# A change to a kernel

A Trainium2 kernel in raw Bass. Each change is traced through the code before it is run; then its result is given, and at the end why.

## The inputs

From the reference program:

~~~python
D_MODEL = 1024
BATCH = 1
SEQ = 128
DEPTH = 2
DEC_BATCH = 1
DEC_SEQ = 512
PAST_LEN = 128
GRID_W = 64
N_EVEN = (DEPTH + 1) // 2
N_ODD = DEPTH // 2
HA_HEADS = 4
HA_DK = 128
HA_DV = 128
HA_W = HA_HEADS * HA_DK
CHUNK = 32
MLA_HEADS = 8
MLA_DN = 64
MLA_DR = 32
MLA_DV = 64
MLA_Q_RANK = 384
MLA_KV_RANK = 256
ROPE_BASE = 10000.0
Q_BLOCK = 128
AB_IN = 5 * HA_W + MLA_Q_RANK + MLA_KV_RANK + MLA_DR
AB_OUT = HA_HEADS * HA_DV + MLA_HEADS * MLA_DV
AB_SPLITS = (HA_W, 2 * HA_W, 3 * HA_W, 4 * HA_W, 5 * HA_W, 5 * HA_W + MLA_Q_RANK, 5 * HA_W + MLA_Q_RANK + MLA_KV_RANK)
SC_W = 512
SC_K = 3
CF_W = 512
CF_K = 31
CD_IN = 3 * SC_W + 2 * CF_W
CD_OUT = SC_W + CF_W
CD_SPLITS = (SC_W, 2 * SC_W, 3 * SC_W, 3 * SC_W + CF_W)
N_GROUPS = 4
EXP_PER_GROUP = 8
N_EXPERTS = N_GROUPS * EXP_PER_GROUP
EXP_FF = 128
TOP_K = 2
ALPHA = (2.0 * DEPTH) ** 0.25
BETA = (8.0 * DEPTH) ** -0.25
LN_EPS = 1e-5
RMS_EPS = 1e-6
F32 = jnp.float32
~~~

The reference program's inputs, by name, type and shape:

~~~text
x_prompt: float32 [1, 128, 1024]
x_sample: float32 [1, 512, 1024]
state_hgrn_fwd: float32 [1, 1, 4, 128, 128]
state_hgrn_bwd: float32 [1, 1, 4, 128, 128]
cache_mla_ckv: float32 [1, 1, 128, 256]
cache_mla_krope: float32 [1, 1, 128, 32]
c: float32 [1, 1024]
c_ctx: float32 [1024]
mod_w: float32 [2, 1024, 6144]
mod_b: float32 [2, 6144]
ln_g: float32 [2, 2, 1024]
ln_b: float32 [2, 2, 1024]
ab_w_in: float32 [1, 1024, 3232]
ab_w_out: float32 [1, 1024, 1024]
hgrn_lb_logits: float32 [2, 2, 512]
hgrn_norm_g: float32 [1, 128]
mla_q_norm_g: float32 [1, 384]
mla_w_uq: float32 [1, 384, 768]
mla_kv_norm_g: float32 [1, 256]
mla_w_ukv: float32 [1, 256, 1024]
cd_w_in: float32 [1, 1024, 2560]
cd_w_out: float32 [1, 1024, 1024]
sc_conv_w: float32 [1, 3, 512]
cf_conv_w: float32 [1, 31, 512]
cf_conv_b: float32 [1, 512]
cf_ln_g: float32 [1, 512]
cf_ln_b: float32 [1, 512]
moe_w_group: float32 [2, 1024, 4]
moe_w_expert: float32 [2, 1024, 32]
moe_w_gate: float32 [2, 32, 1024, 128]
moe_w_up: float32 [2, 32, 1024, 128]
moe_w_down: float32 [2, 32, 128, 1024]
~~~

## The kernel

This version passes the check below. Parts that the changes do not touch are left out, as marked.

~~~python
import concourse.bass as bass
from concourse import mybir
from contextlib import ExitStack
import numpy as np
D = 1024
KD = D // 128
NT = 5
NLAT = 512
NTOK = 640
CH = 32
HA, DK = 4, 128
MH, DN, DR, DV = 8, 64, 32, 64
QR, KVR = 384, 256
AB_IN = 5 * 512 + QR + KVR + DR
# ... lines 15 to 20 left out
CXW = 15 + 512 + 15 + 128 + 15
COW = 656
NOROW = 8192.0
SL = 64
# ... lines 25 to 32 left out
NFIRST = 131
COFF = {}
_at = 0
for _n, _w in CONST_COLS:
# ... lines 37 to 42 stand in the diff
        a, b = COFF[name]
        c[rows, a:b] = value
# ... lines 45 to 64 left out
    put("cos", slice(None), np.tile(np.cos(ang), (4, 1)))
# ... lines 66 to 77 left out
FIRST_MODS = [("mod", 0), ("mod", 1), ("modb", 0), ("mod", 2), ("modb", 1), ("mod", 3), ("modb", 2), ("modb", 3)]
# ... lines 79 to 99 left out
CD_ORDER = (3, 4, 1, 2, 0)
CD_BEHIND = {(0, 1): [("mean",)], (0, 2): [("var", 0), ("var", 1)]}
TAP_ROUNDS = (7, 4, 2)
# ... lines 103 to 117 stand in the diff
                    g.append(("xT", 0, 1))
# ... lines 119 to 143 left out
            for c in range(2):
                for j in range(4):
                    g.append(("hq", c, j))
                    if (c, j) == (0, 0):
                        g.append(("o", 3, 4))
# ... lines 149 to 167 stand in the diff
            slot = name[1]
            continue
        where[name] = (slot, used[slot])
        used[slot] += 1
        slot = (slot + 1) % 4
    return where
def build(nc, A, O):
# ... lines 175 to 178 left out
    GROUP = psum_groups()
    FILL = fill_groups()
    ctx = ExitStack()
    with ctx:
        def sb(name, shape, dt=f32):
            return ctx.enter_context(nc.sbuf_tensor(name, shape, dt))
        def sem(name):
            return ctx.enter_context(nc.semaphore(name))
        C = sb("consts", [128, NCONST])
        X = sb("x_tm", [128, NT, D])
        HT = sb("h_cm", [128, KD, NTOK])
        OT = sb("mix_cm", [128, KD, NTOK])
        W = sb("weights", [128, 3 * 4096])
        GR = sb("gate_rows", [128, 2048])
        LNR = sb("ln_rows", [128, 2, 1024])
        Z = sb("scratch", [128, 15360])
# ... lines 195 to 198 left out
        VC = sb("vectors_cm", [128, 44])
        CW = sb("taps_cm", [128, 124])
        LBT = sb("lower_bound", [128, 3, 8])
# ... lines 202 to 227 left out
        PS = ctx.enter_context(nc.psum_tensor("ps", [128, 4, 1024], f32))
# ... lines 229 to 231 left out
        ident = const("ident")
        HD = nc.dram_tensor("h_rows", [NTOK, D], f32).ap()
        PARTD = nc.dram_tensor("mod_part_rows", [2, 4, 4, 2, D], f32).ap()
        MODD = nc.dram_tensor("mod_rows", [2, 4, 2, D], f32).ap()
        YD = nc.dram_tensor("expert_rows", [2 * NTOK, D], f32).ap()
        slot_full = [sem(f"slot_full{i}") for i in range(4)]
        slot_free = [sem(f"slot_free{i}") for i in range(4)]
# ... lines 239 to 245 stand in the diff
        rms_sd, norm_ready, cq_turned = sem("rms_sd"), sem("norm_ready"), sem("cq_turned")
# ... lines 247 to 251 left out
        hs_full, h_masked = sem("hs_full"), sem("h_masked")
        hk_full, h_turned = sem("hk_full"), sem("h_turned")
# ... lines 254 to 256 left out
        o_sd, o_ready = sem("o_sd"), sem("o_ready")
# ... lines 258 to 261 left out
        d_hst = [sem(f"d_hst{i}") for i in range(2)]
        d_wr = sem("d_wr")
        rt_hot, d_lnb, wr_folded, rows_ready = sem("rt_hot"), sem("d_lnb"), sem("wr_folded"), sem("rows_ready")
        rt_exp_in, rt_exp, rt_mask, rt_ready = sem("rt_exp_in"), sem("rt_exp"), sem("rt_mask"), sem("rt_ready")
        d_y = [sem(f"d_y{t}") for t in range(NT)]
        pair_diag, b_scaled, mod_folded, h_half, row_mean, row_var = (sem("pair_diag"), sem("b_scaled"), sem("mod_folded"), sem("h_half"),
# ... lines 268 to 287 stand in the diff
            return PS[:, GROUP[name][0], :]
        def open_group(pe, *name):
            if name in FILL:
                at_least(pe, fill_free, FILL[name])
                return
            slot, uses = GROUP[name]
            at_least(pe, slot_free[slot], uses)
        def close_group(ins, *name):
            ins.then_inc(fill_full if name in FILL else slot_full[GROUP[name][0]], 1)
        def filled(eng, *name):
            if name in FILL:
                eng.wait_ge(fill_full, FILL[name] + 1)
            else:
                eng.wait_ge(slot_full[GROUP[name][0]], GROUP[name][1] + 1)
        def release(ins, *name):
            ins.then_inc(fill_free if name in FILL else slot_free[GROUP[name][0]], 1)
        def emptied(eng, *name):
            if name in FILL:
                eng.wait_ge(fill_free, FILL[name] + 1)
            else:
                eng.wait_ge(slot_free[GROUP[name][0]], GROUP[name][1] + 1)
# ... lines 309 to 316 left out
        def at_least(eng, which, value):
            if not isinstance(value, int) or value > 0:
                eng.wait_ge(which, value)
        V1, V2, V3 = GR[0:96, 0:128], GR[0:44, 128:256], GR[0:124, 256:384]
        def z(a, n):
            return Z[:, a:a + n]
        CQ = z(0, 3360).rearrange("p (t c) -> p t c", t=NT)
# ... lines 324 to 333 left out
        OTF = OT[:, :, :].rearrange("p a b -> p (a b)")
# ... lines 335 to 338 left out
        HQ = z(0, 2560).rearrange("p (h t) -> p h t", h=4)
# ... lines 340 to 342 left out
        HO = z(12800, 2560).rearrange("p (t c) -> p t c", t=NT)
        HTF = HT[:, :, :].rearrange("p a b -> p (a b)")
# ... lines 345 to 400 left out
        GATE_ROW, NORM_ROWS = GR[0:1, :], GR[32:33, :]
# ... lines 402 to 406 left out
        CXP = z(2560, 4 * CXW).rearrange("p (j t) -> p j t", j=4)
        UP = z(5300, 4 * CXW).rearrange("p (j t) -> p j t", j=4)
# ... lines 409 to 417 left out
        def slot3(s):
            return W[:, 4096 * s:4096 * (s + 1)] if s < 3 else (OTF[:, 0:4096] if s == 3 else XF[:, 0:4096])
        def col_chunk(w, a, b):
            return w.rearrange("(k p) n -> p k n", p=128)[:, :, a:b]
        WITEM = {}
        items = []
        in_slot = [None, None, None, None, ("rows",)]
        words_in = [0, 0, 0, 0, 0]
# ... lines 426 to 432 stand in the diff
            parts = [(slot3(s)[:, 0:4096].rearrange("p (k n) -> p k n", k=8), col_chunk(A["mod_w"][l], c * 512, c * 512 + 512))]
            item(("mod", l, c), s, ("mod", l, c), parts)
        def proj_item(name, s, last, w, a, b):
            n = b - a
            item(name, s, last, [(slot3(s)[:, 0:8 * n].rearrange("p (k n) -> p k n", k=8), col_chunk(w, a, b))])
# ... lines 438 to 450 stand in the diff
            mod_item(l, c, 4 if a % 2 else 1)
# ... lines 452 to 472 left out
        def rows_stored(l, c):
# ... lines 474 to 484 stand in the diff
        def expert_down(p, i):
# ... lines 486 to 496 stand in the diff
            def store_row(l, c):
# ... lines 498 to 515 left out
            def load_folds(l):
                for g in range(2):
                    for i in range(2):
                        sp.dma_start(MR[16 * g + 8 * i:16 * g + 8 * i + 8, 0, 0:128],
                                     MODD[l, 1 + i, g].rearrange("(r p) -> r p", p=128)).then_inc(d_mod, 16)
            def load_item(n):
                it = WITEM[items[n]]
# ... lines 523 to 529 stand in the diff
                wg = A["moe_w_gate"][l].rearrange("e (p k) f -> e p (k f)", k=KD)
                wu = A["moe_w_up"][l].rearrange("e (p k) f -> e p (k f)", k=KD)
                if isinstance(e, int):
                    g, u, dn = wg[e], wu[e], A["moe_w_down"][l, e]
                else:
                    g = wg[bass.ds(e, 1)].rearrange("e p c -> (e p) c")
                    u = wu[bass.ds(e, 1)].rearrange("e p c -> (e p) c")
                    dn = A["moe_w_down"][l][bass.ds(e, 1)].rearrange("e f d -> (e f) d")
                sp.dma_start(expert_gu(p, i)[:, 0:1024], g).then_inc(first, 16)
                sp.dma_start(expert_gu(p, i)[:, 1024:2048], u).then_inc(first, 16)
                sp.dma_start(expert_down(p, i), dn).then_inc(second, 16)
            for l in range(2):
# ... lines 542 to 547 stand in the diff
                    if items[n] == ("mod",) + ATTN_MODS[15]:
# ... lines 549 to 553 left out
                    if items[n] == ("wo", 0, 1):
                        sp.wait_ge(h_mul, 12)
                        sp.wait_ge(d_mod, MOD_DMAS)
# ... lines 557 to 565 stand in the diff
# ... lines 566 to 575 left out
                if l == 0:
# ... lines 577 to 580 left out
# ... lines 581 to 587 stand in the diff
                for u in range(NP0):
# ... lines 589 to 599 stand in the diff
                        for u in range(4):
# ... lines 601 to 607 stand in the diff
# ... lines 608 to 614 left out
        def _(pool):
# ... lines 616 to 621 left out
            pool.dma_start(V2[19:23, :], A["cf_conv_b"][0].rearrange("(k p) -> k p", p=128)).then_inc(d_vec, 16)
            pool.dma_start(V2[23:27, :], A["cf_ln_g"][0].rearrange("(k p) -> k p", p=128)).then_inc(d_vec, 16)
# ... lines 624 to 630 stand in the diff
            pool.dma_start(CC[:, KVR:288], A["cache_mla_krope"][0, 0]).then_inc(d_cache, 16)
# ... lines 632 to 657 left out
            for l in range(2):
# ... lines 659 to 691 left out
                def second_norm_rows():
                    pool.wait_ge(x_ready, 10 * l + 5)
                    filled(pool, "xT", 1, 2)
                    pool.dma_start(LNR[:, 0, :], A["ln_g"][l, 1].partition_broadcast(128)).then_inc(d_lnb, 16)
                    pool.dma_start(LNR[:, 1, :], A["ln_b"][l, 1].partition_broadcast(128)).then_inc(d_lnb, 16)
# ... lines 697 to 712 stand in the diff
# ... lines 713 to 715 left out
                    if u < NP0 - 2:
# ... lines 717 to 726 stand in the diff
                    with pool.Fori(0, quads) as j:
# ... lines 728 to 742 stand in the diff
                pool.wait_ge(m["g0"], quads * 16 + (4 * NP0 + 16))
                pool.wait_ge(m["g1"], quads * 16 + (4 * NP0 + 16))
# ... lines 745 to 755 left out
        def _(act):
# ... lines 757 to 766 left out
                    ins = A_(HT[:, k, t * 128:t * 128 + 128], ps("xT", 0, t)[:, k * 128:k * 128 + 128], ACT.Identity,
                             bias=MC[:, 0, 0, k, g:g + 1], scale=MC[:, 0, 1, k, g:g + 1])
# ... lines 769 to 794 left out
            def h_evac1(t):
                g = 0 if t < 4 else 1
                filled(act, "xT", 1, t)
                for k in range(KD if t < 4 else 4):
# ... lines 799 to 806 stand in the diff
            for t in range(NT):
                filled(act, "cq", t)
                release(A_(CQ[:, t, :], ps("cq", t)[:, 0:672], ACT.Copy), "cq", t)
# ... lines 810 to 942 left out
            for i in range(20):
# ... lines 944 to 957 left out
                if u == 3 and n:
# ... lines 959 to 968 stand in the diff
# ... lines 969 to 972 left out
                A_(X[:, t, :], ZT[:, b, :], ACT.Identity, bias=NB[:, t:t + 1], scale=RSD[:, t, 1:2]).then_inc(ln_normed, 1)
# ... lines 974 to 980 stand in the diff
# ... lines 981 to 1008 left out
                            src = ps("cd", c, j)
# ... lines 1010 to 1046 left out
                def turned(n0, u):
# ... lines 1048 to 1054 stand in the diff
                        at_least(act, m["hid"], n0 + (u - 1))
                        A_(SG[:, u % 2, :], pair_bank(u)[:, 0:128], ACT.Silu).then_inc(m["sg"], 1)
# ... lines 1057 to 1071 stand in the diff
                        release(A_(dst[:, h, :], ps(kind, l, h), ACT.Copy), kind, l, h)
# ... lines 1073 to 1090 left out
        def _(dve):
# ... lines 1092 to 1119 left out
                src = ps("modb", l, c)[:, 0:8].rearrange("p (k g) -> p k g", g=2)
# ... lines 1121 to 1130 left out
                    ins = V.tensor_scalar(HT[:, k, t * 128:t * 128 + 128], ps("xT", 0, t)[:, k * 128:k * 128 + 128],
                                          MC[:, 0, 1, k, g:g + 1], MC[:, 0, 0, k, g:g + 1], ALU.mult, ALU.add)
# ... lines 1133 to 1154 left out
            chain(V.reciprocal(LBS[:, 2, :], LBS[:, 2, :]))
# ... lines 1156 to 1162 stand in the diff
            chain(ins)
# ... lines 1164 to 1445 left out
            for l in range(2):
# ... lines 1447 to 1454 stand in the diff
                dve.wait_ge(d_g1, 16 * (l + 1))
# ... lines 1456 to 1618 left out
                def extra_blocks():
                    chain(V.tensor_tensor(XI[:, 0:32], XE[:, 0:32], NXB[:, 1:33], ALU.add))
                    chain(V.tensor_tensor(RS[:, 8, 0:NEXTRA // 4], XI[:, 31:32].to_broadcast([128, NEXTRA // 4]), const("quads"), ALU.is_gt))
                    chain(V.tensor_reduce(RS[:, 7, 0:1], RS[:, 8, 0:NEXTRA // 4], AX.X, ALU.add))
                    chain(V.tensor_copy(RI[:, :], RS[:, 7, 0:1]))
                    chain(V.tensor_tensor(EXW, XI[:, 0:32].unsqueeze(1).to_broadcast([128, NEXTRA, NE]),
                                          const("iota")[:, 0:NEXTRA].unsqueeze(2).to_broadcast([128, NEXTRA, NE]), ALU.is_le))
                    chain(V.tensor_reduce(EXF, EXW, AX.X, ALU.add))
                    V.tensor_scalar(EXI[:, :], EXF, float(NE - 1), None, ALU.min).then_inc(rt_ready, 1)
# ... lines 1628 to 1641 left out
                def pairs(n0, s0, count):
                    turned(n0, 0)
                    for u in range(count):
                        dve.wait_ge(m["sg"], n0 + (u + 1))
                        at_least(dve, m["ht"], n0 + (u - 1))
                        V.tensor_tensor(HID[:, u % 2, :], pair_bank(u)[:, 128:256], SG[:, u % 2, :], ALU.mult).then_inc(m["hid"], 1)
                        dve.wait_ge(m["ht"], n0 + (u + 1))
                        at_least(dve, m["down"], n0 + (u - 1))
                        V.tensor_copy(HIDT[:, u % 2, :], pair_bank(u)[:, 256:384]).then_inc(m["hc"], 1)
                        if u + 1 < count:
                            turned(n0, u + 1)
# ... lines 1653 to 1662 stand in the diff
# ... lines 1663 to 1681 left out
                    release(V.tensor_tensor(ZT[:, b, :], ps("ys", l, t), R5[:, g, :], ALU.mult), "ys", l, t)
# ... lines 1683 to 1706 left out
                        ins = V.tensor_scalar(HT[:, k, 512:640], ps("xT", 1, 4)[:, k * 128:k * 128 + 128],
                                              MC[:, 1, 1, k, 1:2], MC[:, 1, 0, k, 1:2], ALU.mult, ALU.add)
# ... lines 1709 to 1718 left out
        def _(pe):
# ... lines 1720 to 1729 left out
            def mod_turn(l, c):
# ... lines 1731 to 1733 left out
                    ins = T.matmul(ps("modb", l, c)[:, 2 * b:2 * b + 2], MR[:, c % 2, b * 128:b * 128 + 128],
                                   const("sel"), start=True, stop=True)
                close_group(ins, "modb", l, c)
# ... lines 1737 to 1743 stand in the diff
                    ins = T.transpose(ps("xT", 0, t)[:, k * 128:k * 128 + 128], X[:, t, k * 128:k * 128 + 128], ident)
# ... lines 1745 to 1769 left out
                        ins = T.matmul(ps("ys", l, t)[:, c], pair_diagonal(k * NT + t), YB[k][:, t, c],
                                       start=(k == 0), stop=(k == 1))
# ... lines 1772 to 1776 left out
                    ins = T.transpose(ps("xT", 1, t)[:, k * 128:k * 128 + 128], X[:, t, k * 128:k * 128 + 128], ident)
                close_group(ins, "xT", 1, t)
            def broadcast_row(kind, l, h, ones, row):
                open_group(pe, kind, l, h)
                for b in range(2):
# ... lines 1782 to 1793 stand in the diff
            def project_cm(name, w, col):
                open_group(pe, *name)
                for a, b in ((0, 512), (512, 640)):
                    if b == 640 and name[0] == "cd":
                        emptied(pe, "xT", 1, 4)
                        pe.wait_ge(h_half, NT + 1)
                    for k in range(KD):
                        ins = T.matmul(ps(*name)[:, a:b], w[:, k, col:col + 128], HT[:, k, a:b],
                                       start=(k == 0), stop=(k == KD - 1))
                close_group(ins, *name)
            def project_tm(name, src, t, parts, between=None):
                open_group(pe, *name)
                for at, w in parts:
                    if at and between is not None:
                        between(ins)
                    for k in range(KD):
                        ins = T.matmul(ps(*name)[:, at:at + w.shape[2]], src[:, k, t * 128:t * 128 + 128], w[:, k, :],
                                       start=(k == 0), stop=(k == KD - 1))
                close_group(ins, *name)
            def first_out(w0, w1):
                open_group(pe, "y", 1, 0)
                for half in range(2):
                    for at, w in ((0, w0), (512, w1)):
                        for k in range(4 * half, 4 * half + 4):
                            if at == 0:
                                pe.wait_ge(cd_out if half else cd_out_v, k % 4 + 1)
                            ins = T.matmul(ps("y", 1, 0)[:, at:at + 512], OT[:, k, 0:128], w[:, k, :], start=(k == 0), stop=(k == KD - 1))
# ... lines 1821 to 1827 stand in the diff
            v = ps("vec")
            T.matmul(v[:, 192:288], V1[:, :], C[0:96, 0:96], start=True, stop=True)
# ... lines 1830 to 1839 stand in the diff
            def value_rows(kb):
# ... lines 1841 to 1844 left out
                for r in range(2):
# ... lines 1846 to 1858 stand in the diff
# ... lines 1859 to 2034 left out
            def filler(piece):
# ... lines 2036 to 2056 left out
                else:
# ... lines 2058 to 2060 left out
                    for k in range(KD):
# ... lines 2062 to 2067 stand in the diff
                if i < 19:
# ... lines 2069 to 2071 left out
                if i < 19:
# ... lines 2073 to 2092 stand in the diff
                    for t in range(4):
# ... lines 2094 to 2097 left out
                                for j in range(4)][-1]
# ... lines 2099 to 2105 stand in the diff
                                    open_group(pe, *name)
# ... lines 2107 to 2131 left out
                for kind, t in OUT_ORDER:
                    if (kind, t) in IN_LAST_TILE:
# ... lines 2134 to 2143 stand in the diff
                        if l == 1 and t == 2:
# ... lines 2145 to 2214 left out
                def down(n0, u, at_pair):
# ... lines 2216 to 2223 left out
                    ins.then_inc(m["down"], 1)
                def main_turn(u):
# ... lines 2226 to 2241 stand in the diff
                with pe.If(quads > 0):
# ... lines 2243 to 2249 stand in the diff
                        for u in range(2):
                            pe.wait_ge(m[f"xw{u}"], j * 64 + 64)
# ... lines 2252 to 2278 left out
def kernel(**inputs):
# ... lines 2280 to 2282 left out
    arrays, A, O = {}, {}, {}
# ... lines 2284 to 2286 left out
    for name, a in arrays.items():
        A[name[3:]] = nc.dram_tensor(name, a.shape, mybir.dt.from_np(a.dtype), kind="ExternalInput").ap()
    for name, shape in _OUTS:
        O[name] = nc.dram_tensor("out_" + name, shape, mybir.dt.float32, kind="ExternalOutput").ap()
# ... lines 2291 to 2293 left out
~~~

## The check

Each version is built for the chip and then run in the instruction-level simulator with its race detector on. The run must end, and the outputs must be finite and agree with the reference within bounds. A version can fail by a data race, a semaphore race, a deadlock, NaN or inf, wrong values, a read of memory that it has not written, or a refusal by the build. The simulator fills memory that was never written with NaN and refuses most reads of bytes that still belong to an earlier tile.

## Change 1, to the kernel above

~~~diff
--- before.py
+++ after.py
@@ -37,6 +37,7 @@
     COFF[_n] = (_at, _at + _w)
     _at += _w
 NCONST = _at
+RING = 5
 def constants():
     c = np.zeros((128, NCONST), np.float32)
     def put(name, rows, value):
@@ -103,15 +104,20 @@
 OUT_ORDER = [("y", 0), ("oaT", 4), ("ab", 0), ("y", 1), ("hT", 0), ("y", 2), ("bias", 0), ("hT", 1), ("lg", 0), ("y", 3), ("hT", 2), ("lg", 1),
              ("y", 4), ("hT", 3), ("lg", 2), ("lg", 3), ("hT", 4), ("lg", 4)]
 IN_LAST_TILE = [("hT", 3), ("lg", 2)]
-COMBINE_ORDER = [[("slot", 0), ("gate", 0), ("gate", 1), ("ys", 0), ("ys", 1), ("ys", 2), ("xT", 0), ("ys", 3), ("xT", 1), ("ys", 4), ("xT", 2), ("xT", 3), ("xT", 4)],
+EARLY_CD = [(CD_ORDER[0], j) for j in range(2)]
+COMBINE_ORDER = [[("slot", 1), ("gate", 0), ("gate", 1), ("slot", 0), ("ys", 0), ("slot", 3), ("ys", 1), ("ys", 2), ("xT", 0), ("slot", 3), ("ys", 3), ("slot", 1), ("xT", 1),
+                  ("cd", 0, 0), ("slot", 0), ("ys", 4), ("xT", 2), ("cd", 0, 1), ("slot", 3), ("cd", 1, 0), ("cd", 1, 1),
+                  ("slot", 1), ("xT", 3), ("cd", 0, 2), ("cd", 1, 2), ("slot", 0), ("xT", 4), ("cd", 0, 3), ("cd", 1, 3),
+                  ("cd", 0, 4), ("cd", 1, 4), ("slot", 1)],
                  [("slot", 0), ("gate", 0), ("gate", 1), ("norm", 0), ("norm", 1)] + [("ys", t) for t in range(NT)]]
 def psum_groups():
     g = [("vec",)]
     for l in range(2):
         if l == 0:
-            g += [(kind, 0, c) for kind, c in FIRST_MODS]
+            g += [(kind, 0, c) for kind, c in FIRST_MODS[:-1]]
         if l == 0:
             g.append(("xT", 0, 0))
+            g += [(kind, 0, c) for kind, c in FIRST_MODS[-1:]]
             for t in range(NT):
                 g.append(("cq", t))
                 if t == 0:
@@ -149,19 +155,27 @@
                     if (c, j) in PROJ_MODS:
                         g.append(("mod",) + PROJ_MODS[c, j])
             g += [("hv", t) for t in range(NT)]
-            g += [("oaT", t) for t in (3, 2, 1, 0)]
+            g += [("slot", 0), ("y", 0, 0), ("slot", 2), ("oaT", 0), ("oaT", 2), ("slot", 1)]
         else:
             for c in CD_ORDER:
                 for j in range(4):
-                    g += [("cd", c, j)] + CD_BEHIND.get((c, j), [])
+                    if (c, j) not in EARLY_CD:
+                        g += [("cd", c, j)] + CD_BEHIND.get((c, j), [])
         for kind, t in OUT_ORDER:
+            if (kind, l, t) == ("y", 0, 0):
+                continue
             if kind != "oaT":
                 g.append((kind, l, t))
             elif l == 0:
                 g.append((kind, t))
         g += [("clock", l, 0), ("ct", l), ("clock", l, 1), ("tb", l), ("clock", l, 2)]
-        for kind, t in COMBINE_ORDER[l]:
-            g.append((kind, t) if kind == "slot" else (kind, 1 if kind == "xT" else l, t))
+        for kind, *at in COMBINE_ORDER[l]:
+            if kind == "slot":
+                g.append((kind, *at))
+            elif kind != "cd":
+                g.append((kind, 1 if kind == "xT" else l, at[0]))
+            elif at[1] == 0:
+                g.append(("cd",) + EARLY_CD[at[0]])
     where, used, slot = {}, [0] * 4, 0
     for name in g:
         if name[0] == "slot":
@@ -239,7 +253,7 @@
         w_full = [sem(f"w_full{i}") for i in range(5)]
         vec_step, act_step, pool_step = sem("vec_step"), sem("act_step"), sem("pool_step")
         d_vec_a = sem("d_vec_a")
-        d_const, d_const_b, d_vec, d_cache = sem("d_const"), sem("d_const_b"), sem("d_vec"), sem("d_cache")
+        d_first, d_const_b, d_vec, d_cache = sem("d_first"), sem("d_const_b"), sem("d_vec"), sem("d_cache")
         d_x = [sem(f"d_x{i}") for i in range(2)]
         mod_summed, d_kv_out, d_xr = sem("mod_summed"), sem("d_kv_out"), sem("d_xr")
         c_silu, act_inputs = sem("c_silu"), sem("act_inputs")
@@ -268,20 +282,21 @@
                                                            sem("row_mean"), sem("row_var"))
         ln_shift, ln_normed = sem("ln_shift_ready"), sem("ln_normed")
         moe_done = sem("moe_done")
-        cd_pad, cd_conv, cd_sq, cd_sd, cd_u = (sem("cd_pad"), sem("cd_conv"), sem("cd_sq"), sem("cd_sd"), sem("cd_u"))
+        cd_conv, cd_sq, cd_sd, cd_u = (sem("cd_conv"), sem("cd_sq"), sem("cd_sd"), sem("cd_u"))
         cd_out, cd_up = sem("cd_out_a"), sem("cd_up")
         cd_out_v = sem("cd_out_v")
         d_out = sem("d_out")
         def moe_sems(l):
             names = ["xw0", "xw1", "xwd0", "xwd1", "g0", "g1", "t", "xa", "xv", "gu", "sg", "hid", "ht", "hc",
-                     "down", "ya", "yv", "s0", "s1", "s_ix", "pool_passed", "x_slot"]
+                     "down", "ya", "yv", "s0", "s1", "s_ix", "x_slot"]
             return {n: sem(f"moe{l}_{n}") for n in names}
         MS = [moe_sems(l) for l in range(2)]
-        pair_gu = [sem(f"pair_gu{i}") for i in range(4)]
-        pair_down = [sem(f"pair_down{i}") for i in range(4)]
+        pair_gu = [sem(f"pair_gu{i}") for i in range(RING)]
+        pair_down = [sem(f"pair_down{i}") for i in range(RING)]
         gathered = [sem(f"gathered{i}") for i in (2, 3)]
         d_r5 = sem("d_r5")
         z_ready, y_half = sem("z_ready"), sem("y_half")
+        pool_passed = sem("pool_passed")
         def ps(*name):
             if name in FILL:
                 return bank(3)
@@ -426,7 +441,7 @@
         WITEM["rows",] = {"last": ("xT", 0, NT - 1)}
         def item(name, s, last, parts):
             words_in[s] += 16 * len(parts)
-            WITEM[name] = {"slot": s, "value": words_in[s], "parts": parts, "last": last, "before": in_slot[s]}
+            WITEM[name] = {"slot": s, "full": s, "value": words_in[s], "parts": parts, "last": last, "before": in_slot[s]}
             in_slot[s] = name
             items.append(name)
         def mod_item(l, c, s):
@@ -438,13 +453,16 @@
         for c in range(4):
             mod_item(0, c, c)
         w_in = A["ab_w_in"][0]
-        proj_item(("cqa",), 1, ("cq", 4), w_in, 2560, 3072)
+        cqa_to, cqa_from = slot3(1)[:, 0:4096].rearrange("p (k n) -> p k n", k=8), col_chunk(w_in, 2560, 3072)
+        item(("cqa",), 1, ("cq", 4), [(cqa_to[:, 4:8, :], cqa_from[:, 4:8, :])])
         proj_item(("cqb",), 2, ("cq", 4), w_in, 3072, AB_IN)
         item(("uq",), 0, ("qN", 3), [(slot3(0)[:, 0:2304].rearrange("p (k n) -> p k n", k=3),
                                       A["mla_w_uq"][0].rearrange("(k p) n -> p k n", p=128))])
         item(("ukv",), 2, ("kN", 3), [(slot3(2)[:, 1280:3328].rearrange("p (k n) -> p k n", k=2),
                                        A["mla_w_ukv"][0].rearrange("(k p) n -> p k n", p=128))])
-        WITEM["ukv",]["before"] = None
+        words_in[2] -= 16
+        words_in[3] += 16
+        WITEM["ukv",].update(before=None, full=3, value=words_in[3])
         def hq_item(c, s):
             proj_item(("hq", c), s, ("hq", c, 3), w_in, c * 512, c * 512 + 512)
         for a, (l, c) in enumerate(ATTN_MODS):
@@ -474,11 +492,13 @@
             return sum(1 for k in range(12 * l + c + 1) if k % 2 == c % 2 and k % 12 >= 4)
         def weights(pe, *name):
             it = WITEM[name]
-            pe.wait_ge(w_full[it["slot"]], it["value"])
+            pe.wait_ge(w_full[it["full"]], it["value"])
             return slot3(it["slot"])
         NP0 = NE // 2
         EXPERT_AT = [[(W, 0), (W, 3072)], [(W, 6144), (W, 9216)],
-                     [(HTF, 0), (HTF, 3072)], [(Z, 1024), (OTF, 0)]]
+                     [(HTF, 0), (HTF, 3072)], [(Z, 1024), (OTF, 0)], [(OTF, 3072), (GR, 0)]]
+        def uses(p, l):
+            return l * len(range(p, NP0, RING))
         def expert_gu(p, i):
             words, at = EXPERT_AT[p][i]
             return words[:, at:at + 2048]
@@ -486,11 +506,13 @@
             words, at = EXPERT_AT[p][i]
             if p == 2 and i == 1:
                 return z(0, 1024)
+            if p == 4:
+                return C[:, COFF["cos"][0]:COFF["cos"][0] + 1024] if i == 0 else z(9216, 1024)
             return words[:, at + 2048:at + 3072]
         block = ctx.enter_context(nc.Block())
         @block.sync
         def _(sp):
-            sp.dma_start(C[:, 0:NFIRST], A["consts"][:, 0:NFIRST]).then_inc(d_const, 16)
+            sp.dma_start(C[:, 0:NFIRST], A["consts"][:, 0:NFIRST]).then_inc(d_first, 16)
             xs = A["x_sample"][0].rearrange("(t p) d -> p t d", p=128)
             def retire(name):
                 filled(sp, *WITEM[name]["last"])
@@ -523,7 +545,7 @@
                 if it["before"] is not None:
                     retire(it["before"])
                 for dst, src in it["parts"]:
-                    sp.dma_start(dst, src).then_inc(w_full[it["slot"]], 16)
+                    sp.dma_start(dst, src).then_inc(w_full[it["full"]], 16)
                 if it["before"] is not None and it["before"][1:] in ROW_MODS:
                     store_row(*it["before"][1:])
             def load_expert(l, e, p, i, first, second):
@@ -542,6 +564,9 @@
                 m = MS[l]
                 lo, hi = (0, N_ITEMS0) if l == 0 else (N_ITEMS0, len(items))
                 for n in range(lo, hi):
+                    if items[n] == ("cqa",):
+                        retire(WITEM[items[n]]["before"])
+                        sp.dma_start(cqa_to[:, 0:4, :], cqa_from[:, 0:4, :]).then_inc(d_first, 16)
                     load_item(n)
                     if items[n] == ("mod",) + ATTN_MODS[14]:
                         load_parts(0)
@@ -557,9 +582,9 @@
                         load_rows(0, 4, R4, d_r)
                         load_rows(0, 3, R3, d_r)
                     if n == 3:
-                        sp.dma_start(X[:, 0, :], xs[:, 0, :]).then_inc(d_x[0], 16)
+                        sp.dma_start(X[:, 0:2, :], xs[:, 0:2, :]).then_inc(d_x[0], 16)
                     if n == 5:
-                        sp.dma_start(X[:, 1:4, :], xs[:, 1:4, :]).then_inc(d_x[1], 16)
+                        sp.dma_start(X[:, 2:4, :], xs[:, 2:4, :]).then_inc(d_x[1], 16)
                         sp.dma_start(X[:, 4, :], A["x_prompt"][0]).then_inc(d_x[1], 16)
                         sp.dma_start(C[:, NFIRST:NCONST], A["consts"][:, NFIRST:NCONST]).then_inc(d_const_b, 16)
                     if items[n] == ("wo", 1, 0):
@@ -581,7 +606,7 @@
                     sp.wait_ge(fill_full, len(FILL))
                     sp.wait_ge(d_state, 64)
                 def load_main(u, i):
-                    load_expert(l, 2 * u + i, u % 4, i, pair_gu[u % 4], pair_down[u % 4])
+                    load_expert(l, 2 * u + i, u % RING, i, pair_gu[u % RING], pair_down[u % RING])
                 load_main(1, 1)
                 load_main(2, 0)
                 retire(("wo", l, 1))
@@ -589,11 +614,15 @@
                     if u == 2:
                         filled(sp, "lg", l, 4)
                         sp.wait_ge(h_ready, 5 * l + 5)
-                    at_least(sp, m["down"], u - 3)
+                    if u == 4:
+                        sp.wait_ge(rt_ready, l + 1)
+                        sp.wait_ge(rows_ready, 2 * l + 2)
+                        sp.wait_ge(d_hst[0], 16 * 3 * (l + 1))
+                        sp.wait_ge(d_hst[1], 16 * 2 * (l + 1))
+                    at_least(sp, m["down"], u - RING + 1)
                     for i in range(2):
                         if (u, i) not in ((1, 1), (2, 0)):
                             load_main(u, i)
-                sp.wait_ge(rt_ready, l + 1)
                 quads = sp.value_load(RI[0:1, 0:1], min_val=0, max_val=NEXTRA // 4)
                 with sp.If(quads > 0):
                     with sp.Fori(0, quads) as j:
@@ -601,7 +630,7 @@
                             e = sp.value_load(EXI[0:1, bass.ds(j * 4 + u, 1)], min_val=0, max_val=NE - 1)
                             if u % 2 == 0:
                                 sp.wait_ge(m["x_slot"], j * 2 + (1 + u // 2))
-                            load_expert(l, e, u // 2, u % 2, m[f"xw{u // 2}"], m[f"xwd{u // 2}"])
+                            load_expert(l, e, 1 + u // 2, u % 2, m[f"xw{u // 2}"], m[f"xwd{u // 2}"])
                 sp.wait_ge(moe_done, l + 1)
                 for t in range(NT):
                     for k in range(2):
@@ -624,7 +653,7 @@
             pool.dma_start(V2[27:31, :], A["cf_ln_b"][0].rearrange("(k p) -> k p", p=128)).then_inc(d_vec, 16)
             pool.dma_start(V2[31:43, :], A["sc_conv_w"][0].rearrange("t (k p) -> (t k) p", p=128)).then_inc(d_vec, 16)
             pool.dma_start(V2[43:44, :], A["hgrn_norm_g"][0:1, :]).then_inc(d_vec, 16)
-            pool.wait_ge(d_x[0], 16)
+            pool.wait_ge(d_first, 32)
             pool.dma_start(CKG[:, :], A["mla_kv_norm_g"][0].partition_broadcast(128)).then_inc(d_cache, 16)
             pool.dma_start(CQG[:, :], A["mla_q_norm_g"][0].partition_broadcast(128)).then_inc(d_cache, 16)
             pool.dma_start(CC[:, 0:KVR], A["cache_mla_ckv"][0, 0]).then_inc(d_cache, 16)
@@ -697,16 +726,12 @@
                 def column(dst, which, n, cnt):
                     nc.gpsimd.tensor_copy(dst, TIY[:, which, bass.ds(n, 1)]).then_inc(m["s_ix"], 1)
                     pool.wait_ge(m["s_ix"], cnt)
-                    pool.sem_inc(m["pool_passed"], 1)
+                    pool.sem_inc(pool_passed, 1)
                 pool.wait_ge(rows_ready, 2 * l + 1)
                 for u in range(4):
                     gather(u, TIY[:, 0, u:u + 1])
                 pool.wait_ge(rows_ready, 2 * l + 2)
                 pool.wait_ge(d_mod, MOD_DMAS * 2)
-                pool.dma_start(GATE_ROW, MODD[l, 3:4].rearrange("i g c -> i (g c)")).then_inc(d_r5, 16)
-                if l:
-                    pool.dma_start(NORM_ROWS[:, 0:1024], A["ln_g"][l, 1:2, :]).then_inc(d_lnb, 16)
-                    pool.dma_start(NORM_ROWS[:, 1024:2048], A["ln_b"][l, 1:2, :]).then_inc(d_lnb, 16)
                 for u in range(NP0):
                     par = u % 2
                     if u in (6, 8):
@@ -717,10 +742,12 @@
                         gather(u % 4, TIY[:, 0, u + 4:u + 5])
                     pool.wait_ge(m["ya"], u + 1)
                     pool.wait_ge(m["yv"], u + 1)
-                    if u in (NP0 - 4, NP0 - 3):
-                        pool.sem_inc(m["x_slot"], 1)
                     at_least(pool, m[f"s{par}"], 16 * (u // 2))
                     scatter(par, TIY[:, 1, u:u + 1])
+                pool.dma_start(GATE_ROW, MODD[l, 3:4].rearrange("i g c -> i (g c)")).then_inc(d_r5, 16)
+                if l:
+                    pool.dma_start(NORM_ROWS[:, 0:1024], A["ln_g"][l, 1:2, :]).then_inc(d_lnb, 16)
+                    pool.dma_start(NORM_ROWS[:, 1024:2048], A["ln_b"][l, 1:2, :]).then_inc(d_lnb, 16)
                 pool.wait_ge(rt_ready, l + 1)
                 quads = pool.value_load(RI[0:1, 0:1], min_val=0, max_val=NEXTRA // 4)
                 with pool.If(quads > 0):
@@ -728,15 +755,15 @@
                         for u in range(2):
                             pool.wait_ge(m["t"], j * 2 + (NP0 + u + 1))
                             pool.wait_ge(m[f"g{u}"], j * 16 + 4 * NP0 + 16)
-                            pool.sem_inc(m["pool_passed"], 1)
+                            pool.sem_inc(pool_passed, 1)
                             column(IXG[:, u:u + 1], 0, j * 2 + (NP0 + u + 2), j * 4 + (2 * u + 1))
                             gather(u, IXG[:, u:u + 1])
                             pool.wait_ge(m[f"s{u}"], j * 16 + 8 * NP0)
-                            pool.sem_inc(m["pool_passed"], 1)
+                            pool.sem_inc(pool_passed, 1)
                             column(IXY[:, u:u + 1], 1, j * 2 + (NP0 + u), j * 4 + (2 * u + 2))
                             pool.wait_ge(m["ya"], j * 2 + (NP0 + u + 1))
                             pool.wait_ge(m["yv"], j * 2 + (NP0 + u + 1))
-                            pool.sem_inc(m["x_slot"], 1)
+                            pool.sem_inc(pool_passed, 1)
                             scatter(u, IXY[:, u:u + 1])
                 pool.wait_ge(m["s0"], quads * 16 + 8 * NP0)
                 pool.wait_ge(m["s1"], quads * 16 + 8 * NP0)
@@ -799,8 +826,8 @@
                     ins = A_(HT[:, k, t * 128:t * 128 + 128], ps("xT", 1, t)[:, k * 128:k * 128 + 128], ACT.Identity,
                              bias=MC[:, 1, 0, k, g:g + 1], scale=MC[:, 1, 1, k, g:g + 1])
                 release(ins, "xT", 1, t)
-            for c in range(4):
-                emptied(act, "modb", 0, c)
+            emptied(act, "modb", 0, 0)
+            emptied(act, "modb", 0, 2)
             act.wait_ge(act_inputs, 2)
             h_evac0(0)
             h_evac0(1)
@@ -959,10 +986,13 @@
                     head_norm(n - 1)
             head_norm(4)
             act.wait_ge(ho_full, 20)
-            for t in (3, 2, 1, 0, 4):
-                filled(act, "oaT", t)
-                release(A_(OT[:, 0:4, t * 128:t * 128 + 128], ps("oaT", t)[:, 0:512].rearrange("p (j c) -> p j c", j=4),
-                           ACT.Identity, scale=VC[:, 43:44]), "oaT", t)
+            for t in range(NT):
+                pair, half = t // 2 * 2, t % 2
+                filled(act, "oaT", pair)
+                ins = A_(OT[:, 0:4, t * 128:t * 128 + 128], ps("oaT", pair)[:, 512 * half:512 * half + 512].rearrange("p (j c) -> p j c", j=4),
+                         ACT.Identity, scale=VC[:, 43:44])
+                if half or t == 4:
+                    release(ins, "oaT", pair)
             act.wait_ge(act_inputs, 2)
             act.wait_ge(d_state, 64)
             def ln_scale(q, t):
@@ -974,7 +1004,7 @@
             for l in range(2):
                 m = MS[l]
                 if l == 1:
-                    act.wait_ge(cd_pad, 6)
+                    act.wait_ge(act_inputs, 9)
                     def first_gated_taps():
                         act.wait_ge(cd_up, 5)
                         for j in range(4):
@@ -1048,7 +1078,7 @@
                     act.wait_ge(m["t"], n0 + (u + 1))
                     at_least(act, m["gu"], n0 + (u - 1))
                     A_(XGT[:, u % 2, 0:512], turned_bank(0), ACT.Copy).then_inc(m["xa"], 1)
-                def pairs(n0, s0, count):
+                def pairs(n0, s0, count, frees):
                     turned(n0, 0)
                     for u in range(count):
                         act.wait_ge(m["gu"], n0 + (u + 1))
@@ -1057,15 +1087,17 @@
                         if u + 1 < count:
                             turned(n0, u + 1)
                         act.wait_ge(m["down"], n0 + (u + 1))
+                        if u in frees:
+                            act.sem_inc(m["x_slot"], 1)
                         at_least(act, m[f"s{u % 2}"], s0 + 16 * (u // 2))
                         A_(ZT[:, u % 2, 0:512], result_bank(u, 0), ACT.Copy).then_inc(m["ya"], 1)
                 emptied(act, "tb", l)
-                pairs(0, 0, NP0)
+                pairs(0, 0, NP0, (NP0 - 5, NP0 - 4))
                 act.wait_ge(rt_ready, l + 1)
                 quads = act.value_load(RI[0:1, 0:1], min_val=0, max_val=NEXTRA // 4)
                 with act.If(quads > 0):
                     with act.Fori(0, quads) as j:
-                        pairs(j * 2 + NP0, j * 16 + 8 * NP0, 2)
+                        pairs(j * 2 + NP0, j * 16 + 8 * NP0, 2, (0, 1))
                 def broadcast(kind, dst):
                     for h in range(2):
                         filled(act, kind, l, h)
@@ -1156,7 +1188,7 @@
             chain(V.tensor_tensor(LBT[:, 0, :], LBS[:, 0, :], LBS[:, 2, :], ALU.mult))
             chain(V.tensor_tensor(LBT[:, 1, :], LBS[:, 1, :], LBS[:, 2, :], ALU.mult))
             chain(V.tensor_scalar(LBT[:, 2, :], LBT[:, 1, :], -1.0, None, ALU.mult))
-            dve.wait_ge(d_const, 16)
+            dve.wait_ge(d_first, 16)
             for k in range(2):
                 for t in range(NT):
                     ins = V.tensor_scalar(PAY[:, k, t:t + 1], const("pidx"), 128.0 * t + k * NTOK + 1.0, None, ALU.add)
@@ -1447,8 +1479,8 @@
                 m = MS[l]
                 if l == 1:
                     for a in (0, 527, 670):
-                        V.memset(CXP[:, :, a:a + 15], 0.0).then_inc(cd_pad, 1)
-                        V.memset(UP[:, :, a:a + 15], 0.0).then_inc(cd_pad, 1)
+                        V.memset(CXP[:, :, a:a + 15], 0.0).then_inc(act_inputs, 1)
+                        V.memset(UP[:, :, a:a + 15], 0.0).then_inc(act_inputs, 1)
                     gated_convolutions()
                 if l == 0:
                     dve.wait_ge(d_xr, 32)
@@ -1653,10 +1685,9 @@
                         dve.wait_ge(m["down"], n0 + (u + 1))
                         at_least(dve, m[f"s{u % 2}"], s0 + 16 * (u // 2))
                         V.tensor_copy(ZT[:, u % 2, 512:1024], result_bank(u, 1)).then_inc(m["yv"], 1)
-                        if count == NP0 and u == 2:
-                            extra_blocks()
                         if count == NP0 and u == 4:
                             weights_of_pairs()
+                extra_blocks()
                 pairs(0, 0, NP0)
                 dve.wait_ge(rt_ready, l + 1)
                 quads = dve.value_load(RI[0:1, 0:1], min_val=0, max_val=NEXTRA // 4)
@@ -1737,7 +1768,7 @@
             def side(kind, l, c):
                 {"mod": mod_product, "modb": mod_turn}[kind](l, c)
             def x_turn0(t):
-                pe.wait_ge(d_x[0 if t == 0 else 1], 16 if t == 0 else 32)
+                pe.wait_ge(d_x[0 if t < 2 else 1], 16 if t < 2 else 32)
                 at_least(pe, h_half, t if t > 1 else 0)
                 open_group(pe, "xT", 0, t)
                 for k in range(KD):
@@ -1782,12 +1813,29 @@
                     at = 1024 * h + 512 * b
                     ins = T.matmul(ps(kind, l, h)[:, 512 * b:512 * b + 512], ones, row[:, at:at + 512], start=True, stop=True)
                 close_group(ins, kind, l, h)
+            def early_projection(i, t):
+                name = ("cd",) + EARLY_CD[i]
+                w = w8(weights(pe, "cd", EARLY_CD[i][0]))
+                col = 128 * EARLY_CD[i][1]
+                if t == 0:
+                    open_group(pe, *name)
+                emptied(pe, "xT", 1, t)
+                if t == 4:
+                    pe.wait_ge(h_half, NT + 1)
+                for k in range(KD):
+                    ins = T.matmul(ps(*name)[:, t * 128:t * 128 + 128], w[:, k, col:col + 128], HT[:, k, t * 128:t * 128 + 128],
+                                   start=(k == 0), stop=(k == KD - 1))
+                if t == 4:
+                    close_group(ins, *name)
             def combine(l):
                 pe.wait_ge(pair_diag, 2 * NT * (l + 1))
-                for kind, t in COMBINE_ORDER[l]:
-                    if kind == "slot" or kind in ("gate", "norm"):
+                for kind, *at in COMBINE_ORDER[l]:
+                    t = at[0]
+                    if kind in ("slot", "gate", "norm"):
                         continue
-                    if kind == "ys":
+                    if kind == "cd":
+                        early_projection(*at)
+                    elif kind == "ys":
                         mixed_sum(l, t)
                     else:
                         x_turn1(t)
@@ -1821,7 +1869,7 @@
                 close_group(ins, "y", 1, 0)
             def w8(words, n=512):
                 return words[:, 0:8 * n].rearrange("p (k n) -> p k n", k=8)
-            pe.wait_ge(d_const, 16)
+            pe.wait_ge(d_first, 16)
             pe.wait_ge(d_vec, 16 * 6)
             pe.wait_ge(d_vec_a, 16 * 11)
             pe.wait_ge(c_silu, 1)
@@ -1830,10 +1878,11 @@
             T.matmul(v[:, 16:60], V2[:, :], C[0:44, 0:44], start=True, stop=True)
             close_group(T.matmul(v[:, 64:188], V3[:, :], C[0:124, 0:124], start=True, stop=True), "vec")
             emptied(pe, "vec")
-            for kind, c in FIRST_MODS:
+            for kind, c in FIRST_MODS[:-1]:
                 side(kind, 0, c)
             x_turn0(0)
-            wa, wb = w8(weights(pe, "cqa")), w8(slot3(WITEM[("cqb",)]["slot"]), AB_IN - 3072)
+            side(FIRST_MODS[-1][0], 0, FIRST_MODS[-1][1])
+            wa, wb = w8(slot3(WITEM[("cqa",)]["slot"])), w8(slot3(WITEM[("cqb",)]["slot"]), AB_IN - 3072)
             uq = slot3(WITEM[("uq",)]["slot"])[:, 0:2304].rearrange("p (k n) -> p k n", k=3)
             ukv = slot3(WITEM[("ukv",)]["slot"])[:, 1280:3328].rearrange("p (k n) -> p k n", k=2)
             wv = ukv.rearrange("p k (h c) -> p k h c", h=8)[:, :, :, 64:128]
@@ -1846,13 +1895,27 @@
                     ins = T.matmul(ps("v", kb)[:, 0:512].rearrange("p (h c) -> p h c", h=8),
                                    CKVT[:, r, kb * 128:kb * 128 + 128], wv[:, r], start=(r == 0), stop=(r == 1))
                 close_group(ins, "v", kb)
-            def second_rows(_):
+            def first_latents():
+                open_group(pe, "cq", 0)
+                emptied(pe, "xT", 0, 0)
+                pe.wait_ge(d_first, 32)
+                for k in range(4):
+                    T.matmul(ps("cq", 0)[:, 0:512], HT[:, k, 0:128], wa[:, k, :], start=(k == 0), stop=False)
+                pe.wait_ge(h_half, 1)
+                weights(pe, "cqa")
+                for k in range(4, KD):
+                    T.matmul(ps("cq", 0)[:, 0:512], HT[:, k, 0:128], wa[:, k, :], start=False, stop=(k == KD - 1))
                 x_turn0(1)
                 weights(pe, "cqb")
+                for k in range(KD):
+                    ins = T.matmul(ps("cq", 0)[:, 512:512 + wb.shape[2]], HT[:, k, 0:128], wb[:, k, :], start=(k == 0), stop=(k == KD - 1))
+                close_group(ins, "cq", 0)
+            first_latents()
             for t in range(NT):
-                emptied(pe, "xT", 0, t)
-                pe.wait_ge(h_half, t + 1)
-                project_tm(("cq", t), HT, t, [(0, wa), (512, wb)], second_rows if t == 0 else None)
+                if t:
+                    emptied(pe, "xT", 0, t)
+                    pe.wait_ge(h_half, t + 1)
+                    project_tm(("cq", t), HT, t, [(0, wa), (512, wb)])
                 if t + 2 < NT:
                     x_turn0(t + 2)
                 turn_normed(t - 1 if t else NT)
@@ -2062,6 +2125,9 @@
                         ins = T.matmul(bank(3)[:, 0:256], HT[:, k, t * 128:t * 128 + 128], w[:, k, 256 * half:256 * half + 256],
                                        start=(k == 0), stop=(k == KD - 1))
                     close_group(ins, *piece)
+            def attention_part(at, w):
+                for k in range(4, KD):
+                    T.matmul(ps("y", 0, 0)[:, at:at + 512], OT[:, k, 0:128], w[:, k, :], start=(k == 4), stop=False)
             scores_keys(0)
             chunk_products(0)
             for i in range(20):
@@ -2073,20 +2139,36 @@
                     chunk_products(i + 1)
                 for piece in FILL_AT[i][1]:
                     filler(piece)
+                if i == 19:
+                    pe.wait_ge(h_masked, 20)
+                    pe.wait_ge(h_turned, 20)
+                    open_group(pe, "y", 0, 0)
+                    attention_part(0, w8(weights(pe, "wo", 0, 0)))
                 mixed_outputs(i)
+            attention_part(512, w8(weights(pe, "wo", 0, 1)))
             pe.wait_ge(h_masked, 20)
             pe.wait_ge(h_turned, 20)
             pe.wait_ge(h_state, 20)
             pe.wait_ge(ho_free, 20)
             pe.wait_ge(fill_free, len(FILL))
-            def gated_turn(t):
-                pe.wait_ge(o_ready, 4 - t if t < 4 else 5)
-                open_group(pe, "oaT", t)
-                for j in range(4):
-                    ins = T.transpose(ps("oaT", t)[:, j * 128:j * 128 + 128], HO[:, t, j * 128:j * 128 + 128], ident)
-                close_group(ins, "oaT", t)
-            for t in (3, 2, 1, 0):
-                gated_turn(t)
+            def gated_turn(first, count):
+                pe.wait_ge(o_ready, 4 - first if first < 4 else 5)
+                open_group(pe, "oaT", first)
+                for t in range(count):
+                    for j in range(4):
+                        at = 512 * t + 128 * j
+                        ins = T.transpose(ps("oaT", first)[:, at:at + 128], HO[:, first + t, j * 128:j * 128 + 128], ident)
+                close_group(ins, "oaT", first)
+            def recurrent_part():
+                emptied(pe, "oaT", 0)
+                for c in range(2):
+                    w = w8(slot3(WITEM[("wo", 0, c)]["slot"]))
+                    for k in range(4):
+                        ins = T.matmul(ps("y", 0, 0)[:, 512 * c:512 * c + 512], OT[:, k, 0:128], w[:, k, :], start=False, stop=(k == 3))
+                close_group(ins, "y", 0, 0)
+            gated_turn(0, 2)
+            gated_turn(2, 2)
+            recurrent_part()
             for l in range(2):
                 m = MS[l]
                 if l == 1:
@@ -2099,7 +2181,8 @@
                     for c in CD_ORDER:
                         w = w8(weights(pe, "cd", c))
                         for j in range(4):
-                            project_cm(("cd", c, j), w, j * 128)
+                            if (c, j) not in EARLY_CD:
+                                project_cm(("cd", c, j), w, j * 128)
                             for name in CD_BEHIND.get((c, j), []):
                                 if name[0] == "mean":
                                     pe.wait_ge(cd_conv, 4)
@@ -2134,10 +2217,12 @@
                         continue
                     if kind == "oaT":
                         if l == 0:
-                            gated_turn(t)
+                            gated_turn(4, 1)
                     elif kind == "y":
+                        if l == 0 and t == 0:
+                            continue
                         if l == 0:
-                            emptied(pe, "oaT", t)
+                            emptied(pe, "oaT", t // 2 * 2)
                         if l == 1 and t == 0:
                             first_out(w0, w1)
                             continue
@@ -2226,16 +2311,16 @@
                     b = u % 4
                     turn(0, u, b, m[f"g{b}"] if b < 2 else gathered[b - 2], (64 * l if b > 1 else 0) + 16 * (u // 4 + 1))
                 def slot_of_main(u):
-                    return u % 4
+                    return u % RING
                 main_turn(0)
                 for u in range(NP0):
-                    p = u % 4
-                    pe.wait_ge(pair_gu[p], 256 * l + 64 * (u // 4 + 1))
+                    p = u % RING
+                    pe.wait_ge(pair_gu[p], 64 * (uses(p, l) + u // RING + 1))
                     gate_up(0, u, slot_of_main)
                     if u + 1 < NP0:
                         main_turn(u + 1)
                     turn_hidden(0, u)
-                    pe.wait_ge(pair_down[p], 128 * l + 32 * (u // 4 + 1))
+                    pe.wait_ge(pair_down[p], 32 * (uses(p, l) + u // RING + 1))
                     down(0, u, slot_of_main)
                 pe.wait_ge(rt_ready, l + 1)
                 quads = pe.value_load(RI[0:1, 0:1], min_val=0, max_val=NEXTRA // 4)
@@ -2243,7 +2328,7 @@
                     with pe.Fori(0, quads) as j:
                         n0 = j * 2 + NP0
                         def slot_of_extra(u):
-                            return u
+                            return 1 + u
                         def extra_turn(u):
                             turn(n0, u, u, m[f"g{u}"], j * 16 + (4 * NP0 + 16))
                         extra_turn(0)
~~~

### Trace

1. Hunks in order.
- `RING = 5`: ring length.
- `EARLY_CD`, `COMBINE_ORDER`, `psum_groups`: reorder the PSUM slots; ("modb",0,3) goes behind ("xT",0,0), and ("y",0,0) becomes an early group.
- Semaphores: `d_const` becomes `d_first`, `cd_pad` goes into `act_inputs`, two `pool_passed` become one, two rings grow by one.
- Items: `cqa` is split; `ukv` counts on `w_full[3]`.
- Experts: `uses`, a fifth slot in OTF, GR, C and Z.
- SP: waits at `u == 4`, `u - RING + 1`, extras in slots 1 and 2; X loads split 2 and 2.
- Pool: first wait changed, GATE_ROW loads moved behind the main loop, `x_slot` removed.
- ACT: fewer `modb` waits, paired `oaT` evacuation, `x_slot` increments.
- DVE: `extra_blocks()` before `pairs`.
- PE: `first_latents`, `attention_part`, `recurrent_part`, `early_projection`, new counts.

2. Semaphore total. `pair_gu` and `pair_down` add 2; `pool_passed` falls from 2 to 1; `cd_pad` falls by 1. The net is zero. Nothing printed waits on `pool_passed`.

3. Slots at the start. In order: vec 0, mod0 1, mod1 2, modb0 3, mod2 0, modb1 1, mod3 2, modb2 3, xT0 0, modb3 1, cq0 2, xT1 3. PE runs `FIRST_MODS[:-1]`, `x_turn0(0)`, the last side, then opens cq0 before `x_turn0(1)`: the same order. xT0 in slot 0 needs two earlier frees, vec and mod2. A later opener of slot 0 must also follow the DVE half of tile 0; `x_turn0(2)` waits `h_half` 2.

4. Does ACT scale with unwritten MC? It waits modb 0 and 2 only. A chunk is 512 of 1024 columns, so these are shift and scale for k 0..3; k 4..7 need modb 1 and 3. PE agrees with that division: k < 4 after `emptied(pe, "xT", 0, 0)`, k >= 4 after `pe.wait_ge(h_half, 1)`. The loop bounds of `h_evac0` are left out.

5. `d_first`: can the cqa half meet the wait for 16? SP first does `retire(WITEM[items[n]]["before"])`, mod(0,1), which PE fills only after its own `d_first` 16. So the first 16 are complete before the second DMA starts. Pool waits 32, and PE on the way needs `d_vec` 96; the printed vector loads precede that wait on Pool's queue. No cycle is visible.

6. `ukv` on `w_full[3]`: mod(0,3) takes 16, ukv 32, and `before=None` skips a retire. SP reaches ukv after retiring mods 1, 2 and 0, not 3. The DMA page of the Trainium skill warns that two DMAs in flight on one semaphore can meet a wait early. PE's wait of 16 for mod 3 is thus not ordered against ukv by a printed line. mod 3 was issued four items earlier, and mod 2's product ends before cqb starts. This hazard is possible rather than shown; the earlier arrangement gave cqb and ukv the same kind of overlap, which does not remove it.

7. ("y",0,0). The list gives y0 slot 0, oaT0 slot 2, oaT2 slot 3, then oaT4 1, ab 2, y1 3, hT0 0. At i = 19 PE waits `h_masked` 20 and `h_turned` 20; these come from chunk 19, whose scores were issued at i = 18, so no wait is circular. Accumulation: k = 4 starts, k = 5..7 add, then recurrent k = 0..3 add and stop at 3. Each half is a whole 2 KiB bank, and the printed groups between them go to other slots. That slot 0 is free of the loop's outputs rests on the left-out `mixed_outputs`.

8. `oaT` pairs. Pair 0 uses columns 0..1023. ACT evacuates t = 0 and releases at t = 1; t = 2, 3 likewise; t = 4 releases alone. `emptied(pe, "oaT", t // 2 * 2)` gives 0, 2, 2, 4. `o_ready` 4 precedes the turn of 0 and 1. The counts agree.

9. Ring counts. p = 0 holds pairs 0, 5, 10, 15; the others hold three. Layer 1, p = 0, u = 15: 64·(4 + 3 + 1) = 512, which is eight pairs of 64. p = 4, u = 14: 64·(3 + 2 + 1) = 384, six pairs. SP for u = 5 waits `down` 1, for u = 15 `down` 11, each the previous user of the slot.

10. Slot 4 memory. OTF 3072..5119 ends exactly at 8·640 = 5120 and starts after slot 3's 0..3071. GR 0..2047 is all of GR. GATE_ROW now follows Pool's `ya`/`yv` 16, which follow `down` 16, so pair 14's GR reads have ended. 1024 columns of C from cos on are destroyed for layer 1; the widths of the following constants are left out. Z 9216..10239 is guarded by `rt_ready`, `rows_ready` and `d_hst`. The 48 and 32 in layer 0 match tiles 0, 2, 4 and 1, 3.

11. `extra_blocks()` earlier: its `rt_ready` must precede u = 4, and it now does so before any pair. Could EXW overlap rows still being stored? Its address is left out, and the first pair's turned rows no longer come before it. This stays open.

12. `x_slot`. Pairs 11 and 12 are the last users of slots 1 and 2; ACT increments after `down` 12 and 13. SP's j = 0 needs 1 and 2; j = 1 needs 3 and 4, supplied by `frees` (0, 1) of j = 0. PE's `slot_of_extra` is `1 + u`, matching the load.

13. Combine slots, layer 0: gate0 1, gate1 2, ys0 0, ys1 3, ys2 0, xT0 1, ys3 3, xT1 1, cd(3,0) 2, ys4 0, xT2 1, cd(3,1) 3, xT3 1, xT4 0, then cd(3,2) 1 and cd(3,3) 2. PE opens in that order. xT1 now needs xT0 evacuated before ys4; ACT's order there and SP's retire for cd chunk 3 are left out. A dependence on tile 4 would deadlock, but none is printed.

14. `early_projection`: tiles 0..3 share a bank with completed column groups one after another, and `first_mm` clears bits, not data. t = 4 lies in the second bank and waits `h_half` NT + 1, which also covers the DVE read of xT4 before slot 0 is reused.

15. `act.wait_ge(act_inputs, 9)`: six memsets need exactly three earlier increments. Two are implied by the printed waits; the incrementing lines are left out. A total of two would hang.

16. Weighing. The rings, groups and releases that are printed agree; the open places are EXW, the count 9, ACT's order in combine and `ukv`'s shared semaphore. None is a shown failure. The riskiest new access is the expert load into GR, closed against GATE_ROW by the `ya`/`yv` waits. The forecast is a pass, with a race over the moved buffers or semaphores as the likeliest alternative.

Verdict before the run: it passes the check (chance of passing: 66 in 100).

### Result

The version failed with a semaphore race.

~~~text
SemaphoreRace: SP (I-69) increments semaphore 111:w_full3 from 16 to 32 and is not ordered after PE (I-5342)'s wait for it >= 16, which can be met by SP (I-56) (incremented it to 16) and also by this update: on hardware the wait may pass after either.
~~~

## Trying a fix

Step 6 named this hazard. SP (I-69), the `ukv` load, raises `w_full3` from 16 to 32 with no order after PE (I-5342)'s wait for 16 or `mod` 3's increment (I-56). `load_item` must wait out all earlier counts on its semaphore.

~~~diff
--- before.py
+++ after.py
@@ -545,4 +545,5 @@
                 if it["before"] is not None:
                     retire(it["before"])
+                at_least(sp, w_full[it["full"]], it["value"] - 16 * len(it["parts"]))
                 for dst, src in it["parts"]:
                     sp.dma_start(dst, src).then_inc(w_full[it["full"]], 16)
~~~

For `ukv` the new wait is 32 - 16 = 16, so its increment follows the one that PE's wait counted. Every other item waits for the earlier counts on its semaphore likewise. These counts come from DMAs that SP issued before, so no cycle should arise and no semaphore is added. The other open places remain: EXW, the count 9 on `act_inputs`, and ACT's order in combine. A fault hidden there is the main risk; a pass is somewhat likelier. Chance of passing: 62 in 100.

The patched version passed the check.

The passing run confirms that SP's wait on the earlier counts closes the reported race; the patched version was not run on a chip. The patch cures it and keeps `ukv` on `w_full[3]`. It gives up the overlap of `ukv`'s load with any unfinished part of mod 3's. "`load_item` must wait" is too strong: a wait at `ukv` alone would mend this pair.

## Why change 1 failed

The DMA page of the Trainium skill gives the rule: with two DMAs in flight on one semaphore, one engine's second +1 can stand in for another engine's missing one. A chip could therefore read mod 3's weights before they landed (not run). An increment is safe once it is ordered after the wait, or after the increments that the wait counted. Before the change `ukv` counted on `w_full[2]`, so nothing printed mixed with mod 3's count.

The trace in hindsight. Step 6 found the pair, then let it go: "This hazard is possible rather than shown". Its facts were already enough: the retires before `ukv` are of mods 1, 2 and 0, and the check rejects an increment that can stand in for one that the wait counted and is ordered neither after the wait nor after the increments it counted. No bad schedule has to be exhibited.

The comfort offered, "mod 3 was issued four items earlier", is issue order, which the DMA page does not make completion order. "mod 2's product ends before cqb starts" says nothing of mod 3's wait. "The earlier arrangement gave cqb and ukv the same kind of overlap" was no support either: the starting version passed this same check, and the lines that could order those two loads are not all printed. Step 5 had the right test: for `d_first` it showed that the retire of mod(0,1) places the second DMA after the first 16 are complete. Applied to `w_full[3]`, the same test fails.

Step 16 then said of it and three other places "None is a shown failure". The other three, EXW, the count 9 and ACT's order in combine, are untouched by the repair, and the patched version passed the check.

To carry over. When a change moves a DMA's completion to a semaphore that another DMA already uses, show that no smaller-valued wait on that semaphore can also be met by the new increment, for instance because its issue follows that wait or the increments which that wait counts, or raise that wait to cover both. Earlier issue on the same queue does not give that order.
